# A change to a kernel

A Trainium2 kernel in raw Bass. Each change is traced through the code before it is run; then its result is given, and at the end why.

## The inputs

From the reference program:

~~~python
D_MODEL = 1024
BATCH = 1
SEQ = 256
DEPTH = 1
N_HEADS = 8
HEAD_DIM = 64
ATTN_WIDTH = N_HEADS * HEAD_DIM
ATTN_SCALE = HEAD_DIM ** -0.5
IDX_HEADS = 8
IDX_DIM = 64
IDX_SCALE = (IDX_HEADS ** -0.5) * (IDX_DIM ** -0.5)
TOPK_MAX = 256
Q_BLOCK = 128
CONV_CH = 512
CONV_WIDTH = 31
N_BRANCH = 2
N_BUCKETS = 32
MAX_DISTANCE = 128
N_EXPERTS = 32
TOP_K_EXPERTS = 4
D_EXPERT = 1024
SWIGLU_LIMIT = 7.0
SWIGLU_ALPHA = 1.702
PLE_DIM = 256
LN_EPS = 1e-5
DEEPNORM_ALPHA = (2 * DEPTH) ** 0.25
DEEPNORM_BETA = (8 * DEPTH) ** -0.25
IN_SPLITS = [ATTN_WIDTH, ATTN_WIDTH, ATTN_WIDTH, IDX_HEADS * IDX_DIM, IDX_DIM, IDX_HEADS,
             2 * CONV_CH, D_MODEL, D_MODEL]
IN_COLS = sum(IN_SPLITS)
kernel_name = "hybrid_dsa_conformer_moe_block"
_drawn_inputs = setup_inputs
def setup_inputs(seed: int = 0) -> dict:
    key = jax.random.key(seed)
    ks = jax.random.split(key, 26)
    f32 = jnp.float32
    def nrm(k, shape, fan_in, scale=1.0):
        return jax.random.normal(k, shape, f32) * (scale * fan_in ** -0.5)
    def small(k, shape, s=0.02):
        return jax.random.normal(k, shape, f32) * s
    L = DEPTH
    return {
        "x": jax.random.normal(ks[0], (BATCH, SEQ, D_MODEL), f32),
        "p": jax.random.normal(ks[1], (DEPTH, BATCH, SEQ, PLE_DIM), f32),
        "w_in": nrm(ks[2], (L, D_MODEL, IN_COLS), D_MODEL),
        "b_in": small(ks[3], (L, IN_COLS)),
        "w_o_attn": nrm(ks[4], (L, ATTN_WIDTH, D_MODEL), ATTN_WIDTH),
        "w_dw": nrm(ks[5], (L, CONV_WIDTH, CONV_CH), CONV_WIDTH),
        "b_dw": small(ks[6], (L, CONV_CH)),
        "conv_ln_g": 1.0 + small(ks[7], (L, CONV_CH)),
        "conv_ln_b": small(ks[8], (L, CONV_CH)),
        "w_o_conv": nrm(ks[9], (L, CONV_CH, D_MODEL), CONV_CH),
        "w_out": nrm(ks[10], (L, D_MODEL, D_MODEL), D_MODEL, DEEPNORM_BETA),
        "ln1_g": 1.0 + small(ks[11], (L, D_MODEL)),
        "ln1_b": small(ks[12], (L, D_MODEL)),
        "w_router": nrm(ks[13], (L, D_MODEL, N_EXPERTS), D_MODEL),
        "b_router": small(ks[14], (L, N_EXPERTS), 0.01),
        "w_gate_up": nrm(ks[15], (L, N_EXPERTS, D_MODEL, 2 * D_EXPERT), D_MODEL),
        "b_gate_up": small(ks[16], (L, N_EXPERTS, 2 * D_EXPERT)),
        "w_down": nrm(ks[17], (L, N_EXPERTS, D_EXPERT, D_MODEL), D_EXPERT, DEEPNORM_BETA),
        "b_down": small(ks[18], (L, N_EXPERTS, D_MODEL)),
        "w_ple_gate": nrm(ks[19], (L, D_MODEL, D_MODEL), D_MODEL),
        "w_ple_proj": nrm(ks[20], (L, PLE_DIM, D_MODEL), PLE_DIM, DEEPNORM_BETA),
        "ln2_g": 1.0 + small(ks[21], (L, D_MODEL)),
        "ln2_b": small(ks[22], (L, D_MODEL)),
        "rel_bias": small(ks[23], (N_BUCKETS, N_HEADS), 0.5),
    }
def setup_inputs(seed=0):
    import zlib
    import numpy as np
    out = dict(_drawn_inputs(seed))
    spreads = {}
    factors = {'b_dw': 3.281,
     'conv_ln_g': 4.217,
     'conv_ln_b': 4.547,
     'b_router': 3.382,
     'b_gate_up': 8.0,
     'b_down': 6.627,
     'ln2_g': 2.748,
     'ln2_b': 2.828}
    for name, (base, spread) in spreads.items():
        noise = np.random.default_rng([zlib.crc32(name.encode()), seed]).standard_normal(out[name].shape)
        drawn = base * np.exp(spread * noise) if base else spread * noise
        out[name] = __import__('jax').numpy.asarray(drawn.astype(out[name].dtype))
    for name, factor in factors.items():
        out[name] = (out[name] * factor).astype(out[name].dtype)
    return out
~~~

## The kernel

This version passes the check below. Parts that the changes do not touch are left out, as marked.

~~~python
import concourse.bass as bass
from concourse import mybir
from contextlib import ExitStack
import math
import numpy as np
D, S, P = 1024, 256, 128
NT = S // P
KD = D // P
H, HD = 8, 64
TOPK = min(256, S // 4)
IDX_SCALE = (8 ** -0.5) * (64 ** -0.5)
CW, CC = 31, 512
TAPS = 6
assert (CW - 1) % TAPS == 0
NB = 32
NE, TOPE = 32, 4
PD = 256
CAP = 64
WIDE = 2 * CAP
# ... lines 20 to 22 left out
NEG = -1.0e30
BELOW = -3.0e38
TAKEN = -3.4e38
NOT_THERE = 3.4e38
NMORE = (S - WIDE) // CAP
# ... lines 28 to 33 stand in the diff
ES = 11
SLOT = 2048
PAIR = 2 * SLOT
VK = 256 + 72
FRONT = ([("in", QI0, 256), ("in", QI0 + 256, 256), ("in", V0, VK), ("in", KI0, 0)]
# ... lines 39 to 53 left out
def further_passes():
    return np.stack([np.repeat(WIDE + CAP * np.arange(NMORE), NE), np.tile(np.arange(NE), NMORE)], axis=1).astype(np.float32)
# ... lines 56 to 58 left out
    def up(self, k=1):
        self.n += k
        return self.n
def program(nc, x, xT, pT, w_in, consts1, consts2, b_in, w_oa, w_oc, w_out,
            w_gu, w_dn, b_dn, w_pg, w_pp, ln2g, ln2b, relb, out, table):
    F32, I32 = mybir.dt.float32, mybir.dt.int32
    ALU, ACT, AX = mybir.AluOpType, mybir.ActivationFunctionType, mybir.AxisListType
    ctx = ExitStack()
    with ctx:
        def sb(name, shape, dt=F32):
# ... lines 69 to 75 stand in the diff
            return arena[:, at:at + n]
        x1 = view(0, 2048).rearrange("p (t d) -> p t d", t=NT)
        x_sb = x1
        SC = 2048
# ... lines 80 to 92 left out
        spare_row = view(SC + 2048, SLOT)
        XT = view(SC, 1024).rearrange("p (k q c) -> p k q c", k=KD, q=2)
        ysb = view(SC + 1024, 512)
        h_gate, h_up, sg = (view(SC + 2048 + 512 * j, 512) for j in range(3))
        gt, up, act = h_gate, h_up, h_gate
# ... lines 98 to 106 left out
        ring = view(RING, NS * SLOT).rearrange("p (n s) -> p n s", n=NS)
        EX = RING + NS * SLOT
# ... lines 109 to 131 left out
        ident, upper, ones = view(o, P), view(o + 2 * P, P), view(o + 3 * P, P)
# ... lines 133 to 143 left out
        ln1_col = view(o, 2 * KD)
# ... lines 145 to 155 left out
        assert o + 88 >= EX + 5 * PAIR + 512 + NE + 51 + 784 + S
        mv = view(o + 88, 4).rearrange("p (t h) -> p t h", t=NT)
        rstd = view(o + 92, 2)
        epsc = view(o + 94, 1)
        o += 95
        NEP = NE + 2
        mask = view(o, NT * NEP).rearrange("p (t e) -> p t e", t=NT)
        gate = view(o + 68, NT * NEP).rearrange("p (t e) -> p t e", t=NT)
        slot1 = view(o + 136, NT * NEP).rearrange("p (t e) -> p t e", t=NT)
        rl = view(o + 204, NT * NE).rearrange("p (t e) -> p t e", t=NT)
        o += 268
        selg = view(o, 512).rearrange("p (q t h c) -> p q t h c", q=2, t=NT, h=2)
        need = view(o + 512, 1)[0:MORE, :]
        place = view(o + 513, LIST)[0:MORE, :]
# ... lines 170 to 176 stand in the diff
        picked = sb("picked", [P, NT, NE])
        more = sb("more", [1, LIST + 1], I32)
        wide = sb("wide", [1, NE], I32)
        total = [[bank[2 * t + n] for n in range(2)] for t in range(NT)]
# ... lines 181 to 184 left out
        arrived = [sem(f"slot{i}_arrived") for i in range(NS)]
# ... lines 186 to 194 left out
        v_chain = sem("v_chain")
# ... lines 196 to 218 left out
        rl_done, rl_shift, rl_exp = sem("rl_done"), sem("rl_shift"), sem("rl_exp")
        mask_ready, cum_done, more_ready = sem("mask_ready"), sem("cum_done"), sem("more_ready")
        rank_done, list_done = sem("rank_done"), sem("list_done")
        wide_ready = sem("wide_ready")
# ... lines 223 to 228 stand in the diff
        g2_out = sem("g2_out")
        gu_done = sem("gu_done")
        h_out = sem("h_out")
        t_done, t_read = sem("t_done"), sem("t_read")
# ... lines 233 to 243 left out
        def wslot(i):
            return ring[:, (i + 1) % NS, :]
        def front_slot(i, size):
            return view(RING + (i + 1) % NS * SLOT, size)
# ... lines 248 to 256 left out
        def wait_chunk(eng, i):
            eng.wait_ge(arrived[i % NS], 16 * (i // NS + (i % NS not in (0, 1, 3))))
# ... lines 259 to 278 left out
        slots, slot_no, last_in = list(range(ES)), [], []
        for n in range(NMP + CPE):
            i = slots.pop(0)
            last_in.append(max([m for m in range(n) if slot_no[m] == i], default=-1))
            slot_no.append(i)
            if n != PP:
                slots.append(i)
        def place_of(n):
            return ((NF - NS + 1) // 2 % (NS // 2) + slot_no[n]) % ES
# ... lines 288 to 294 left out
        for n in range(NMP + CPE):
            if n == SPARE:
                arrival.append(None)
            elif n - 1 in JOINED:
# ... lines 299 to 308 left out
        def load_pair(sp, n, e, c, piece=None):
            if n == SPARE:
                for to, at in ((spare_row, slice(SLOT, PAIR)), (slot_of(n)[:, 0:SLOT], slice(0, SLOT))):
# ... lines 312 to 320 left out
            if n == NG - 1:
                for half, done in enumerate((e_in[slot_no[n]], last_down_in)):
                    at = slice(half * SLOT, (half + 1) * SLOT)
# ... lines 324 to 358 left out
            return bank[4 * t + j][:, 0:256]
        def gather(pe, b=4, ks=range(KD)):
            for k in ks:
                for t in range(NT):
                    mm = pe.matmul(bank[b + k // 4][:, (k % 4) * P:(k % 4 + 1) * P], x1[:, t, k * P:(k + 1) * P],
                                   sel[:, t, :, :], start=(t == 0), stop=(t == NT - 1))
                if k % 4 == 3:
                    mm.then_inc(gath_done, 1)
        def first_bank(j):
            return bank[(2, 7, 3, 3)[j]]
        def first_gather(pe, t, ks):
            for k in ks:
                if t == 1 and k in (0, 2, 4):
# ... lines 372 to 377 stand in the diff
            for t in range(NT):
                mm = pe.transpose(to[:, t * P:(t + 1) * P], of[:, t].rearrange("p h c -> p (h c)"), ident)
            return mm
        def product(pe, to, rows, w, first, last):
            for half in range(2):
                mm = pe.matmul(to[half * CAP:(half + 1) * CAP, :], rows, w[:, half * 512:(half + 1) * 512],
                               start=first, stop=last)
            return mm
        def turn(pe, rows, to, js=range(4)):
            for j in js:
                mm = pe.transpose(to[:, j * P:(j + 1) * P], rows[:, j * P:(j + 1) * P], ident)
            return mm
        def down_rows(a, i, r):
            at = r * P + i * CAP
            return a[:, at:at + CAP]
        def combine(pe, q, first=False, last=False, done=None, rows=ysb, ts=range(NT)):
            for t in ts:
                for n in range(2):
                    a = n * CAP
                    mm = pe.matmul(total[t][n][:, :], G2[q][a:a + CAP, t * P:(t + 1) * P], rows[a:a + CAP, :],
# ... lines 398 to 401 left out
        def bias_of(e, g, f, n):
            at = g * 8 + f
            return bgu[:, bass.ds(e, 1), at:at + n].rearrange("p e f -> p (e f)").unsqueeze(2).to_broadcast([P, n, CAP])
        def by_bias(a, n):
            return a.rearrange("p (f c) -> p f c", f=n)
        def swiglu(v, e, b, of_gate, of_up, gt, up, to, two, n=None):
# ... lines 408 to 412 left out
            nc.vector.tensor_tensor(by_bias(gt, 8), by_bias(of_gate[:, :], 8), bias_of(e, 0, 0, 8), ALU.add).then_inc(sw_step, 1)
# ... lines 414 to 416 left out
            for j in range(2):
                at = slice(256 * j, 256 * j + 256)
                i = nc.vector.tensor_tensor(by_bias(up[:, at], 4), by_bias(of_up[:, at], 4), bias_of(e, 1, 4 * j, 4), ALU.add)
# ... lines 420 to 422 left out
                elif two:
# ... lines 424 to 432 left out
                nc.vector.scalar_tensor_tensor(up[:, at], up[:, at], 1.0, gt[:, at], ALU.add, ALU.mult
# ... lines 434 to 436 left out
                nc.vector.tensor_tensor(to[:, at], up[:, at], sg[:, at], ALU.mult).then_inc(act_ready, 1 + 2 * skip * j)
        def last_swiglu(v, e):
            r = e * 2
            v.wait_ge(t_done, e * 7 + 2)
            nc.vector.tensor_tensor(by_bias(gt, 8), by_bias(gate_turned[:, :], 8), bias_of(e, 0, 0, 8), ALU.add).then_inc(sw_step, 1)
# ... lines 442 to 445 left out
            nc.vector.tensor_tensor(sg, sg, gt, ALU.mult).then_inc(sw_step, 11)
            v.wait_ge(sw_step, r * 6 + 12)
            v.wait_ge(t_done, e * 7 + 3)
            for j in range(4):
                at = slice(P * j, P * j + P)
                i = nc.vector.scalar_tensor_tensor(by_bias(up[:, at], 2), by_bias(up_turned[:, at], 2), 1.0,
                                                   bias_of(e, 1, 2 * j, 2), ALU.add, ALU.add)
# ... lines 453 to 455 left out
                elif j == 3:
# ... lines 457 to 463 left out
                nc.vector.tensor_tensor(act[:, at], up[:, at], sg[:, at], ALU.mult).then_inc(act_ready, 1)
# ... lines 465 to 468 left out
        def one_hot(v, first):
            nc.vector.tensor_tensor(sel[:, :, :, :],
                                    iota_c[:, 0:CAP].unsqueeze(1).unsqueeze(1).to_broadcast([P, NT, 2, CAP]),
                                    slot1[:, :, bass.ds(first, 2)].unsqueeze(3).to_broadcast([P, NT, 2, CAP]),
                                    ALU.is_equal).then_inc(sel_ready, 1)
        def first_one_hot(v, t, done):
            nc.vector.tensor_tensor(sel[:, t, :, :], iota_c[:, 0:CAP].unsqueeze(1).to_broadcast([P, 2, CAP]),
                                    slot1[:, t, 0:2].unsqueeze(2).to_broadcast([P, 2, CAP]),
                                    ALU.is_equal).then_inc(done, 1)
        def gates_by_slot(v, first, n0):
            v.wait_ge(sel_ready, n0)
            for q in range(2):
                for t in range(NT):
                    nc.vector.tensor_tensor(
                        selg[:, q, t, :, :], sel[:, t, q:q + 1, :].to_broadcast([P, 2, CAP]),
                        gate[:, t, bass.ds(first + q, 1)].unsqueeze(2).to_broadcast([P, 2, CAP]),
                        ALU.mult).then_inc(selg_ready if (q, t) == (1, 1) else selg_part, 1)
# ... lines 486 to 488 left out
        def select_second(v, e, q):
            v.wait_ge(sgt_done, e + 1)
            nc.vector.tensor_tensor(sel_b, iota_c[:, CAP:WIDE].unsqueeze(1).to_broadcast([P, NT, CAP]),
                                    slot1[:, :, bass.ds(e, 1)].to_broadcast([P, NT, CAP]),
                                    ALU.is_equal).then_inc(selb_ready, 1)
            v.wait_ge(selb_ready, 3 * e + 1)
            nc.vector.tensor_scalar(slot1[:, :, bass.ds(e, 1)], slot1[:, :, bass.ds(e, 1)], float(CAP),
                                    None, ALU.subtract).then_inc(selb_ready, 1)
            for t in range(NT):
                nc.vector.tensor_tensor(
                    selg[:, q, t, :, :], sel_b[:, t, :].unsqueeze(1).to_broadcast([P, 2, CAP]),
                    gate[:, t, bass.ds(e, 1)].unsqueeze(2).to_broadcast([P, 2, CAP]),
                    ALU.mult).then_inc(selg_part if t == 0 else selb_ready, 1)
        def xt_part(a, k, of):
            return a.activation(XT[:, k, :, :].rearrange("p q c -> p (q c)"), of[:, (k % 4) * P:(k % 4 + 1) * P], ACT.Identity,
                                bias=ln1_col[:, KD + k:KD + k + 1], scale=ln1_col[:, k:k + 1])
        def xt_out(a, n, b0=4, whole=(True, True)):
            for b in range(2):
                a.wait_ge(gath_done, (n - 2) * 2 + (b + 4))
                if not whole[b]:
                    for k in range(4 * b, 4 * b + 4):
                        i = xt_part(a, k, bank[b0 + b])
                    i.then_inc(xt_half if b == 0 else xt_ready, 1)
                    continue
                a.activation(XT[:, 4 * b:4 * b + 4, :, :], bank[b0 + b][:, :].rearrange("p (k q c) -> p k q c", k=4, q=2),
                             ACT.Identity).then_inc(xt_half if b == 0 else xt_ready, 1)
# ... lines 515 to 518 left out
        with nc.Block() as block:
            @block.sync
            def _(sp):
# ... lines 522 to 532 left out
                for i in range(2, NF):
# ... lines 534 to 536 left out
                    if i >= NS:
                        sp.wait_ge(*front_used(i - NS))
# ... lines 539 to 542 left out
                    if flat is w_in:
                        sp.dma_start(front_slot(i, size).rearrange("p (q m) -> p q m", q=4),
                                     runs.rearrange("(q p m) -> p q m", q=4, p=P)).then_inc(arrived[i % NS], 16)
                    else:
                        sp.dma_start(wslot(i)[:, 0:size], runs.rearrange("(p m) -> p m", p=P)
                                     ).then_inc(arrived[i % NS], 16)
# ... lines 549 to 566 left out
                for n in range(2):
                    sp.dma_start(ysb[n * CAP:n * CAP + NE, :], b_dn[:, n * 512:(n + 1) * 512]).then_inc(bias_rows, 16)
# ... lines 569 to 607 left out
            def _(g):
                n = Tally()
                g.memset(ident, 0.0).then_inc(consts, 1)
                g.memset(upper, 1.0).then_inc(consts, 1)
# ... lines 612 to 614 left out
                g.memset(mask[:, :, :], 0.0).then_inc(consts, 1)
                g.memset(gate[:, :, :], 0.0).then_inc(consts, 1)
                g.memset(slot1[:, :, :], 0.0).then_inc(consts, 1)
                g.iota(iota_c, [[1, WIDE]], base=1, channel_multiplier=0,
# ... lines 619 to 622 left out
                g.affine_select(out=ident, in_=ident, compare_op=ALU.not_equal, fill=1.0, base=0,
                                pattern=[[-1, P]], channel_multiplier=1).then_inc(consts, 1)
                g.affine_select(out=upper, in_=upper, compare_op=ALU.is_gt, fill=0.0, base=0,
# ... lines 626 to 638 left out
                for h in range(0, H, 2):
                    g.tensor_tensor(bias[:, h:h + 2, :], bias[:, h:h + 2, :],
                                    amask.unsqueeze(1).to_broadcast([P, 2, 3 * P]), ALU.add).then_inc(bias_masked, 2)
# ... lines 642 to 645 left out
            def _(pe):
# ... lines 647 to 688 left out
                for t in range(NT):
                    mm = pe.transpose(bank[5][:, t * P:(t + 1) * P], ki_rows[:, t, :], ident)
# ... lines 691 to 741 left out
                def turn_probs(h):
                    if h >= 2:
                        pe.wait_ge(pt_out, h - 1)
                    for j, at in enumerate((0, P, 2 * P)):
                        mm = pe.transpose(bank[4 + h % 2][:, j * P:(j + 1) * P], logit[:, h, at:at + P], ident)
# ... lines 747 to 758 left out
                pe.matmul(bank[7][:, 0:2 * NE], ones, route_sum[:, :], start=True, stop=True).then_inc(sums_done, 1)
# ... lines 760 to 800 left out
                def turn_res(t, j):
# ... lines 802 to 804 left out
                    for k in range(2):
                        mm = pe.transpose(turn_bank(t, j)[:, k * P:(k + 1) * P],
                                          res[:, t, (2 * j + k) * P:(2 * j + k + 1) * P], ident)
# ... lines 808 to 830 left out
                pe.matmul(bank[6][:, 0:NE], upper, mask[:, 0, 0:NE], start=True, stop=True).then_inc(cum_done, 1)
# ... lines 832 to 834 left out
                pe.wait_ge(sel_half, 1)
                pe.matmul(bank[6][:, NE:2 * NE], ones, mask[:, 0, 0:NE], start=True, stop=False)
                pe.wait_ge(res_ready, 8)
                first_gather(pe, 0, range(2))
# ... lines 839 to 845 stand in the diff
                    for t in range(NT):
                        mm = pe.matmul(bank[5][j * NE:(j + 1) * NE, 0:1], mask[:, t, 0:NE], ones[:, 0:1],
                                       start=(t == 0), stop=(t == NT - 1))
                mm.then_inc(cum_done, 1)
                pe.wait_ge(sel_ready, 1)
# ... lines 851 to 855 left out
                def rank_further():
                    pe.matmul(bank[6][0:MORE, RANK:RANK + 1], upper[0:MORE, 0:MORE], need, start=True, stop=True
# ... lines 858 to 867 left out
                def row_of(e, k, w):
                    return spare_row if (e, k) == (0, 7) else w[:, k % 2 * SLOT:(k % 2 + 1) * SLOT]
# ... lines 870 to 876 left out
                def use_gate_up(e, q, weights, wait_xt=False, ends=False):
                    def part(k, g, w):
                        return product(pe, (gate_sum, up_sum)[g], XT[:, k, q, :], w[:, g * 1024:(g + 1) * 1024],
                                       k == 0, k == KD - 1)
                    for k in range(KD - 2):
                        if k % 2 == 0:
                            w = weights(k // 2)
                        if wait_xt and k == 1:
                            first_gather(pe, 1, range(2, 4))
# ... lines 886 to 892 stand in the diff
                        of = w[:, k % 2 * SLOT:(k % 2 + 1) * SLOT]
                        part(k, 0, of)
                        mm = part(k, 1, of)
                        if k % 2 == 1:
                            mm.then_inc(chunk_used, 1)
                        elif wait_xt:
# ... lines 899 to 904 left out
                    if wait_xt:
                        pe.wait_ge(xt_ready, 1)
                    for g in range(2):
                        if g and ends:
                            pe.wait_ge(last_up_in[0], 16)
                        mm = part(KD - 2, g, w[:, 0:SLOT])
# ... lines 911 to 915 left out
                        part(KD - 1, g, spare_row if wait_xt else w[:, SLOT:PAIR]).then_inc(gu_done, 1)
# ... lines 917 to 931 left out
                def first_round(e, q, weights, ks):
                    for k in ks:
# ... lines 934 to 936 left out
                        for g, to in enumerate((gate_sum, up_sum)):
                            product(pe, to, XT[:, k, q, :], w[:, g * 1024:(g + 1) * 1024], k == 0, False)
                def by_moved_row(to, rows, w):
                    for half, of in enumerate((spare_row_moved, w[:, 1536:2048])):
                        mm = pe.matmul(to[half * CAP:(half + 1) * CAP, :], rows, of, start=False, stop=True)
                    return mm
                def use_gate_up_twice(e, q, weights, ahead):
                    for k in range(KD):
# ... lines 945 to 955 left out
                        if k >= ahead:
                            for g, to in enumerate((gate_sum, up_sum)):
                                if (e, k, g) == (0, KD - 1, 1):
                                    mm = by_moved_row(to, XT[:, k, q, :], w)
                                else:
                                    mm = product(pe, to, XT[:, k, q, :], w[:, g * 1024:(g + 1) * 1024], k == 0, k == KD - 1)
# ... lines 962 to 967 left out
                def use_down(e, weights, begins=False, ends=False):
                    pe.wait_ge(sig_in, e * 2 + 2)
                    for i in range(2):
                        w = weights(4 + i)
                        for r in range(4):
# ... lines 973 to 976 left out
                            elif i == 0 and r % 2 == 0:
# ... lines 978 to 985 left out
                def use_down_twice(e, weights):
                    if e % 2 == 1 and e < NE - 1:
                        pe.wait_ge(xt_ready, e // 2 + 2)
# ... lines 989 to 1010 left out
                def next_gather(e):
                    pe.wait_ge(sel_ready, e // 2 + 2)
# ... lines 1013 to 1019 left out
                def turn_bias(to):
                    pe.wait_ge(bias_gates, 1)
                    for t in range(NT):
                        mm = pe.transpose(to[:, t * P:(t + 1) * P], gate_rows[:, t, :], ident)
# ... lines 1024 to 1035 left out
                def spread_gains(e):
                    b = WHOLE.index(e)
                    for j, to in enumerate((gate_sum, up_sum)):
                        if j:
                            pe.wait_ge(g2_out, e + 2)
                        for k in range(4):
                            at = j * KD + 4 * b + k
                            mm = pe.matmul(to[:, k * P:(k + 1) * P], ln1_col[:, at:at + 1].to_broadcast([P, P]), ident,
# ... lines 1044 to 1050 left out
                def one_round(e):
# ... lines 1052 to 1070 left out
                    elif 1 < e < NE - 1:
# ... lines 1072 to 1080 left out
                        pe.wait_ge(g2_out, e + 2)
                def two_rounds(e):
                    q = e % 2
                    weights = lambda c: pair(load_no(e, c))
                    if e and q == 0:
# ... lines 1086 to 1091 stand in the diff
                    if e == 0:
                        rank_further()
                        list_further()
                        pe.wait_ge(more_out, 1)
                        turn_bias(gate_turned)
                        pe.wait_ge(xt_ready, 1)
# ... lines 1098 to 1103 left out
                    for k in range(KD):
                        for t in range(NT):
                            mm = pe.matmul(gate_turned[:, k * CAP:(k + 1) * CAP], x1[:, t, k * P:(k + 1) * P],
# ... lines 1107 to 1122 left out
                    for t in range(NT):
                        mm = pe.transpose(gate_sum[:, t * P:(t + 1) * P],
                                          selg[:, q, t].rearrange("p h c -> p (h c)"), ident)
# ... lines 1126 to 1140 left out
                for e in range(NE):
                    if e % 2 == 0:
                        if e:
                            pe.wait_ge(xt_ready, e // 2 + 1)
# ... lines 1145 to 1155 left out
                for t in range(NT):
                    for n in range(2):
                        pe.wait_ge(h_ready, 2 * t + n + 1)
                        for k in range(4 * n, 4 * n + 4):
                            mm = pe.transpose(bank[4 + 2 * t + n][:, (k % 4) * P:(k % 4 + 1) * P],
                                              h_sb[:, t, k * P:(k + 1) * P], ident)
# ... lines 1162 to 1180 left out
                with pe.Fori(0, n_more) as r:
# ... lines 1182 to 1187 left out
                    pe.wait_ge(sel_ready, r + (NE // 2 + 1))
# ... lines 1189 to 1191 left out
                    pe.wait_ge(xt_ready, r + (NE // 2 + 1))
# ... lines 1193 to 1200 left out
                for t in range(NT):
                    for n in range(2):
                        pe.matmul(total[t][n][:, :], ident, gate[:, 0, NE:NE + 1].to_broadcast([P, 512]),
# ... lines 1204 to 1207 left out
            def _(a):
# ... lines 1209 to 1231 left out
                a.dma_start(table.rearrange("(r c) h i -> (c h) r i", c=NC),
                            tab_sb.unsqueeze(1).to_broadcast([P, P // NC, S + P])).then_inc(tab_out, 16)
# ... lines 1234 to 1281 left out
                def root(t):
                    a.wait_ge(var1, t + 1)
                    a.activation(rstd[:, t:t + 1], mv[:, t, 1:2], ACT.Sqrt, bias=epsc).then_inc(std1, 1)
# ... lines 1285 to 1288 left out
                                 ).then_inc(rt_out, 1)
                root(0)
                for t in range(NT):
                    for j in range(4):
                        turned(t, j)
# ... lines 1294 to 1301 stand in the diff
                    a.wait_ge(gath_done, j + 1)
                    for k in ((2, 3), range(4, KD))[j - 1]:
                        xt_part(a, k, first_bank(k // 2)).then_inc(xt_half if k < KD - 1 else xt_ready, 1)
                a.activation(stats4[:, 0, 0, 0:1], epsc, ACT.Sigmoid)
                top = nc.cur_bb
                flag = a.alloc_register("act_two_rounds")
                def gates_out(e, q, of):
                    a.wait_ge(sgt_done, e + 1)
                    a.activation(G2[q], of[:, 0:S], ACT.Identity).then_inc(g2_out, 1)
                def sums_out(e):
                    a.wait_ge(gu_done, e * 2 + 1)
# ... lines 1313 to 1348 left out
                def two_rounds(e):
# ... lines 1350 to 1359 left out
                    for b in range(2):
# ... lines 1361 to 1363 left out
                        else:
                            for k in range(4):
                                at = 4 * b + k
                                i = a.activation(XT_b[:, at, :], of[:, k, :], ACT.Identity,
                                                 bias=ln1_col[:, KD + at:KD + at + 1], scale=ln1_col[:, at:at + 1])
# ... lines 1369 to 1419 left out
                for t in range(NT):
# ... lines 1421 to 1424 left out
                    a.activation(rstd[:, t:t + 1], mv[:, t, 1:2], ACT.Sqrt, bias=epsc).then_inc(std2, 1)
            @block.vector
            def _(v):
# ... lines 1428 to 1432 left out
                nc.vector.tensor_copy(relb_copies.rearrange("b (c h) -> b c h", h=H),
                                      relb_sb[:, :].unsqueeze(1).to_broadcast([NB, NC, H])).then_inc(first_ready, 1)
                v.wait_ge(small_in, 16)
                nc.vector.tensor_scalar(bq, bT_sb[:, 4:8], 0.125, None, ALU.mult).then_inc(first_ready, 1)
                for t in range(NT):
                    v.wait_ge(v_done, t + 1)
                    nc.vector.tensor_copy(ki_rows[:, t, :].rearrange("p (h d) -> p h d", h=2),
                                          bank[6 + t][:, 256:320].unsqueeze(1).to_broadcast([P, 2, 64])).then_inc(ki_rows_out, 1)
                    nc.vector.tensor_tensor(wsc[:, t, :], bank[6 + t][:, 320:VK], bwi, ALU.add).then_inc(v_chain, 1)
                v.wait_ge(v_chain, c.up(2))
                nc.vector.tensor_scalar(wsc, wsc, IDX_SCALE, None, ALU.mult).then_inc(wi_out, 1)
                v.wait_ge(late_in, 32)
                for t in range(NT):
                    nc.vector.tensor_tensor(v_sb[:, t, 0:256], bank[6 + t][:, 0:256], vb[:, 0:256], ALU.add).then_inc(v_out, 1)
                v.wait_ge(wi_out, 1)
                for h in range(H):
                    v.wait_ge(relu_out, h + 1)
                    for t, (lo, n) in enumerate(((0, P), (P, S))):
                        if h == 0:
                            i = nc.vector.tensor_scalar(score[:, lo:lo + n], relu[:, 0, lo:lo + n],
                                                        wsc[:, t, 0:1], None, ALU.mult)
                        else:
                            v.wait_ge(relu_used, 2 * h - 1 + t)
                            i = nc.vector.scalar_tensor_tensor(score[:, lo:lo + n], relu[:, h % 2, lo:lo + n],
                                                               wsc[:, t, h:h + 1], score[:, lo:lo + n],
                                                               ALU.mult, ALU.add)
# ... lines 1459 to 1471 left out
                nc.vector.tensor_scalar(amask[TOPK:P, 0:P], rest[TOPK:P, 0:P], -3.2e38, NEG, ALU.is_gt, ALU.mult
                                        ).then_inc(chosen, 1)
                nc.vector.tensor_scalar(amask[:, P:3 * P], rest[:, P:3 * P], -3.2e38, NEG, ALU.is_gt, ALU.mult
                                        ).then_inc(chosen, 1)
                v.wait_ge(tab_ready, 1)
                nc.vector.tensor_tensor(route_bias, wr_sb[:, :, :],
                                        ln1_col[:, KD:2 * KD].unsqueeze(2).to_broadcast([P, KD, NE]), ALU.mult
                                        ).then_inc(v_chain, 1)
                v.wait_ge(v_chain, c.up())
                nc.vector.tensor_tensor(wr_sb[:, :, :], wr_sb[:, :, :],
                                        ln1_col[:, 0:KD].unsqueeze(2).to_broadcast([P, KD, NE]), ALU.mult
                                        ).then_inc(v_chain, 1)
                v.wait_ge(v_chain, c.up())
                nc.vector.tensor_reduce(route_sum[:, 0:NE], wr_sb[:, :, :].rearrange("p k e -> p e k"), AX.X, ALU.add
                                        ).then_inc(sums_ready, 1)
                nc.vector.tensor_reduce(route_sum[:, NE:2 * NE], route_bias.rearrange("p k e -> p e k"), AX.X, ALU.add
                                        ).then_inc(sums_ready, 1)
                for t in range(NT):
                    v.wait_ge(v_done, t + 3)
                    nc.vector.tensor_tensor(v_sb[:, t, 256:512], bank[6 + t][:, 0:256], vb[:, 256:512], ALU.add).then_inc(v_out, 1)
                for h in range(H):
                    v.wait_ge(bias_masked, h + 1)
                    v.wait_ge(lg_done, h + 1)
                    nc.vector.tensor_tensor(logit[:, h, :], bank[4 + h % 4][:, 0:3 * P], bias[:, h, :], ALU.add
                                            ).then_inc(lg_out, 1)
                v.wait_ge(lg_out, 8)
                for t, (lo, n) in enumerate(((0, P), (P, S))):
                    nc.vector.tensor_reduce(mx[:, t, :], logit[:, :, lo:lo + n], AX.X, ALU.max).then_inc(v_chain, 1)
# ... lines 1500 to 1505 stand in the diff
                    nc.vector.tensor_tensor(u_sb[:, at, CW - 1:U], cy[:, at, :], cg[:, at, :], ALU.mult).then_inc(v_chain, 1)
                    v.wait_ge(v_chain, c.up())
                    for a in (2 * half, 2 * half + 1):
                        nc.vector.tensor_scalar(cy[:, a, :], u_sb[:, a, 0:S], dw[:, a, 0:1], cv[:, 0, a:a + 1],
                                                ALU.mult, ALU.add).then_inc(v_chain, 1)
                    c.up(2)
                    base = c.n
                    with v.Fori(0, (CW - 1) // TAPS) as i:
                        for k in range(TAPS):
                            j = i * TAPS + (k + 1)
                            for a in (2 * half, 2 * half + 1):
                                v.wait_ge(v_chain, i * (2 * TAPS) + (base - 1 + a % 2 + 2 * k))
                                nc.vector.scalar_tensor_tensor(cy[:, a, :], u_sb[:, a, bass.ds(j, S)],
                                                               dw[:, a, bass.ds(j, 1)], cy[:, a, :],
                                                               ALU.mult, ALU.add).then_inc(v_chain, 1)
                    v.wait_ge(v_chain, c.up(2 * (CW - 1)))
                    if half == 0:
# ... lines 1523 to 1525 left out
                        for t, (lo, n) in enumerate(((0, P), (P, S))):
                            nc.vector.tensor_tensor(logit[:, :, lo:lo + n], logit[:, :, lo:lo + n],
                                                    ssum[:, t, :].unsqueeze(2).to_broadcast([P, H, n]), ALU.mult
                                                    ).then_inc(probs_ready, 1)
                def sum_channels(of, done):
                    nc.vector.tensor_tensor(ch_pair, of[:, 0:2, :], of[:, 2:4, :], ALU.add).then_inc(v_chain, 1)
                    v.wait_ge(v_chain, c.up())
                    nc.vector.tensor_tensor(ch_sum, ch_pair[:, 0, :], ch_pair[:, 1, :], ALU.add).then_inc(done, 1)
                v.wait_ge(sums_done, 1)
                nc.vector.tensor_scalar(route_sum[:, 0:NE], bank[7][:, 0:NE], -1.0, None, ALU.mult).then_inc(v_chain, 1)
                nc.vector.tensor_tensor(route_sum[:, NE:2 * NE], bank[7][:, NE:2 * NE], br, ALU.add).then_inc(v_chain, 1)
# ... lines 1537 to 1539 left out
                nc.vector.tensor_scalar(mean, bank[7][:, 0:S], 1.0 / CC, None, ALU.mult).then_inc(mean_out, 1)
                v.wait_ge(mean_out, 1)
                nc.vector.tensor_tensor(cy[:, :, :], cy[:, :, :], mean.unsqueeze(1).to_broadcast([P, 4, S]),
                                        ALU.subtract).then_inc(centred, 1)
                v.wait_ge(centred, 1)
                nc.vector.tensor_tensor(cg[:, :, :], cy[:, :, :], cy[:, :, :], ALU.mult).then_inc(v_chain, 1)
                v.wait_ge(v_chain, c.up())
                sum_channels(cg, sq_ready)
                def merge(n):
                    v.wait_ge(y_done, n + 1)
                    b = bank[n % 4][:, 0:S]
                    if n < 8:
                        nc.vector.tensor_tensor(merged[:, n, :], b, sga[:, n, :], ALU.mult).then_inc(y_out, 1)
                    else:
                        m = n - 8
                        nc.vector.tensor_tensor(sgc[:, m, :], b, sgc[:, m, :], ALU.mult).then_inc(y_out, 1)
                        v.wait_ge(y_out, n + 1)
                        nc.vector.tensor_tensor(merged[:, m, :], merged[:, m, :], sgc[:, m, :], ALU.add
# ... lines 1558 to 1561 left out
                nc.vector.tensor_tensor(cy[:, :, :], cy[:, :, :], std.unsqueeze(1).to_broadcast([P, 4, S]),
                                        ALU.mult).then_inc(v_chain, 1)
                v.wait_ge(v_chain, c.up())
                for a in range(4):
                    nc.vector.tensor_scalar(cy[:, a, :], cy[:, a, :], cv[:, 1, a:a + 1], cv[:, 2, a:a + 1],
                                            ALU.mult, ALU.add).then_inc(norm_ready, 1)
                for n in range(8):
                    merge(n)
                    if n == 3:
                        v.wait_ge(csig_ready, 1)
                        v.wait_ge(norm_ready, 4)
                        nc.vector.tensor_tensor(cy[:, :, :], cy[:, :, :], cg[:, :, :], ALU.mult).then_inc(conv_ready, 1)
# ... lines 1574 to 1576 left out
                def residual(t, j):
                    at = slice(j * 256, (j + 1) * 256)
                    v.wait_ge(mix_done, 1 if t == 0 else 2 + j)
                    nc.vector.scalar_tensor_tensor(res[:, t, at], x_sb[:, t, at], ALPHA, mix_bank(t, j),
                                                   ALU.mult, ALU.add).then_inc(res_ready, 1)
# ... lines 1582 to 1584 left out
                def moments(t):
                    v.wait_ge(v_chain, c.n)
                    nc.vector.bn_aggr(mv[:, t, :], stats4[:, t, :, :]).then_inc(var1, 1)
                    v.wait_ge(var1, t + 1)
                def normalise(t, j, n):
                    at = slice(j * 256, (j + n) * 256)
                    v.wait_ge(rt_done, 4 * t + j + n)
                    nc.vector.tensor_scalar(x1[:, t, at], res[:, t, at], mv[:, t, 0:1], rstd[:, t:t + 1],
                                            ALU.subtract, ALU.mult).then_inc(x1_ready, 1)
                def one_over(t):
                    v.wait_ge(std1, t + 1)
# ... lines 1596 to 1606 stand in the diff
                    v.wait_ge(v_chain, c.up())
                    nc.vector.memset(top8[:, t, TOPE:8], NOT_THERE).then_inc(v_chain, 1)
                    v.wait_ge(v_chain, c.up())
                    nc.vector.match_replace(picked[:, t, :], top8[:, t, :], rl[:, t, :], TAKEN).then_inc(v_chain, 1)
                    v.wait_ge(v_chain, c.up())
                    nc.vector.tensor_scalar(mask[:, t, 0:NE], picked[:, t, :], TAKEN, None, ALU.is_equal
                                            ).then_inc(mask_ready, 1)
                def late_shift(t):
                    nc.vector.tensor_scalar(rl[:, t, :], rl[:, t, :], top8[:, t, 0:1], None, ALU.subtract
# ... lines 1616 to 1621 left out
                normalise(0, 2, 2)
                residual(1, 0)
                residual(1, 1)
                pick(0)
# ... lines 1626 to 1632 stand in the diff
                v.wait_ge(mask_ready, 1)
                slots(0)
                first_one_hot(v, 0, sel_half)
                residual(1, 3)
                moments(1)
                one_over(1)
                pick(1)
# ... lines 1640 to 1651 stand in the diff
                v.wait_ge(rl_exp, 1)
                nc.vector.tensor_tensor(gate[:, :, 0:NE], rl[:, :, :], mask[:, :, 0:NE], ALU.mult).then_inc(v_chain, 1)
                v.wait_ge(v_chain, c.up())
                nc.vector.tensor_reduce(rstd[:, 0:2], gate[:, :, 0:NE], AX.X, ALU.add).then_inc(v_chain, 1)
                v.wait_ge(v_chain, c.up())
                nc.vector.reciprocal(rstd[:, 0:2], rstd[:, 0:2]).then_inc(v_chain, 1)
                v.wait_ge(v_chain, c.up())
                nc.vector.tensor_tensor(gate[:, :, 0:NE], gate[:, :, 0:NE],
                                        rstd[:, 0:2].unsqueeze(2).to_broadcast([P, NT, NE]), ALU.mult
# ... lines 1661 to 1666 left out
                nc.vector.tensor_scalar(place, iota_e[0:MORE, 0:LIST], bank[6][0:MORE, RANK:RANK + 1], need, ALU.is_equal, ALU.mult
                                        ).then_inc(more_ready, 1)
                v.wait_ge(zeroed, 1)
                nc.vector.tensor_copy(gate_rows.rearrange("p t (h c) -> p t h c", h=2)[:, :, :, 0:NE],
                                      gate[:, :, 0:NE].unsqueeze(2).to_broadcast([P, NT, 2, NE])).then_inc(bias_gates, 1)
# ... lines 1672 to 1680 left out
                def take_gains(e):
                    if e in WHOLE:
# ... lines 1683 to 1685 left out
                        for t in range(NT):
                            nc.vector.tensor_tensor(x1[:, t, at], x1[:, t, at], gate_sum[:, :], ALU.mult).then_inc(x1_scaled, 1)
                        v.wait_ge(gains_spread, 2 * b + 2)
                        for t in range(NT):
                            v.wait_ge(x1_scaled, 2 * b + 1 + t)
                            nc.vector.tensor_tensor(x1[:, t, at], x1[:, t, at], up_sum[:, :], ALU.add).then_inc(x1_whole, 1)
# ... lines 1692 to 1719 left out
                with v.Fori(0, n_more) as r:
# ... lines 1721 to 1723 left out
                    nc.vector.tensor_scalar(slot1[:, :, bass.ds(e, 1)], slot1[:, :, bass.ds(e, 1)], float(CAP),
# ... lines 1725 to 1738 left out
                for n in range(2 * NT):
                    t, at = n // 2, slice((n % 2) * 512, (n % 2 + 1) * 512)
                    v.wait_ge(comb_done, n + 1)
                    nc.vector.scalar_tensor_tensor(h_sb[:, t, at].rearrange("p (r m) -> p r m", r=4),
                                                   x1[:, t, at].rearrange("p (r m) -> p r m", r=4), ALPHA,
                                                   in_rows(total[t][n % 2][:, :], 4),
                                                   ALU.mult, ALU.add).then_inc(h_ready, 1)
                c = Tally()
                for t in range(NT):
                    for j in range(4):
# ... lines 1749 to 1751 left out
                        nc.vector.tensor_tensor(pge[:, t, at], pge[:, t, at], pple[:, t, at], ALU.mult).then_inc(t_chain, 1)
                        v.wait_ge(t_chain, c.up())
                        v.wait_ge(h_ready, 2 * t + j // 2 + 1)
                        nc.vector.tensor_tensor(pge[:, t, at].rearrange("p (m r) -> p m r", r=4),
                                                pge[:, t, at].rearrange("p (m r) -> p m r", r=4),
                                                by_rows(h_sb[:, t, j // 2 * 512:(j // 2 + 1) * 512], 4)[:, j % 2 * 64:(j % 2 + 1) * 64, :],
                                                ALU.add).then_inc(t_chain, 1)
# ... lines 1759 to 1762 left out
                    nc.vector.bn_aggr(mv[:, t, :], stats4[:, t, :, :]).then_inc(var2, 1)
                    v.wait_ge(var2, t + 1)
                    v.wait_ge(ln_in, 32)
                    for j in range(2):
                        at = slice(j * 512, (j + 1) * 512)
                        nc.vector.scalar_tensor_tensor(pge[:, t, at], pge[:, t, at], mv[:, t, 0:1], lng2[:, at],
                                                       ALU.subtract, ALU.mult).then_inc(t_chain, 1)
                        if j == 0:
                            v.wait_ge(std2, t + 1)
                            nc.vector.reciprocal(rstd[:, t:t + 1], rstd[:, t:t + 1]).then_inc(t_chain, 1)
                            c.up()
                        v.wait_ge(t_chain, c.up())
                        nc.vector.scalar_tensor_tensor(pge[:, t, at], pge[:, t, at], rstd[:, t:t + 1], lnb2[:, at],
                                                       ALU.mult, ALU.add).then_inc(out_ready, 1)
# ... lines 1777 to 1840 left out
~~~

## The check

Each version is built for the chip and then run in the instruction-level simulator with its race detector on. The run must end, and the outputs must be finite and agree with the reference within bounds. A version can fail by a data race, a semaphore race, a deadlock, NaN or inf, wrong values, a read of memory that it has not written, or a refusal by the build. The simulator fills memory that was never written with NaN and refuses most reads of bytes that still belong to an earlier tile.

## Change 1, to the kernel above

~~~diff
--- before.py
+++ after.py
@@ -28,6 +28,7 @@
 MORE = NMORE * NE
 LIST = NT * P * TOPE // CAP
 RANK = 3 * NE + LIST + 1
+MARK = 1024.0
 Q0, K0, V0, QI0 = 0, 512, 1024, 1536
 KI0, WI0, CA0, CG0, GA0, GC0, IN_COLS = 2048, 2112, 2120, 2632, 3144, 4168, 5192
 NS = 12
@@ -69,7 +70,7 @@
             return ctx.enter_context(nc.sbuf_tensor(name, shape, dt))
         def sem(name):
             return ctx.enter_context(nc.semaphore(name))
-        ARENA = 31800 + NS * SLOT
+        ARENA = 31932 + NS * SLOT
         arena = sb("arena", [P, ARENA])
         bank = [ctx.enter_context(nc.psum_tensor(f"bank{i}", [P, 512], F32)) for i in range(8)]
         def view(at, n):
@@ -170,7 +171,8 @@
         iota_c = view(o + 529, WIDE)
         stats4 = view(o + 657, 48).rearrange("p (t a b) -> p t a b", t=NT, a=4)
         pT_sb = view(o + 705, 512).rearrange("p (k t) -> p k t", k=2)
-        assert o + 1217 <= ARENA
+        upper_marked, mean_scaled = view(o + 1217, P), view(o + 1345, NT)
+        assert o + 1347 <= ARENA
         sel = sb("sel", [P, 4 * CAP])[:, :].rearrange("p (t q c) -> p t q c", t=NT, q=2)
         route_sum = sb("route_sum", [P, 2 * NE])
         route_bias = view(EX + 20224, KD * NE).rearrange("p (k e) -> p k e", k=KD)
@@ -223,6 +225,7 @@
         sel_ready, selg_ready, selg_part = sem("sel_ready"), sem("selg_ready"), sem("selg_part")
         selb_ready = sem("selb_ready")
         gath_done, xt_half, xt_ready = sem("gath_done"), sem("xt_half"), sem("xt_ready")
+        xt_first = sem("xt_first")
         zeroed, bias_rows, bias_gates = sem("zeroed"), sem("bias_rows"), sem("bias_gates")
         bias_turned, bias_ready = sem("bias_turned"), sem("bias_ready")
         sgt_done = sem("sgt_done")
@@ -372,6 +375,8 @@
                     pe.wait_ge(x1_ready, 3 + k // 2)
                 mm = pe.matmul(first_bank(k // 2)[:, (k % 4) * P:(k % 4 + 1) * P], x1[:, t, k * P:(k + 1) * P],
                                sel[:, t, :, :], start=(t == 0 and k in (0, 2, 4)), stop=(t == 1 and k in (1, 3, 7)))
+                if t == 1 and k == 0:
+                    mm.then_inc(cum_done, 1)
                 if t == 1 and k in (1, 3, 7):
                     mm.then_inc(gath_done, 1)
         def turn_gates(pe, of, to=up_turned):
@@ -839,7 +844,7 @@
                 route(1, range(6, KD))
                 first_gather(pe, 0, range(2, KD))
                 pe.wait_ge(mask_ready, 2)
-                pe.matmul(bank[6][:, NE:2 * NE], upper, mask[:, 1, 0:NE], start=False, stop=True).then_inc(cum_done, 1)
+                pe.matmul(bank[6][:, NE:2 * NE], upper_marked, mask[:, 1, 0:NE], start=False, stop=True).then_inc(cum_done, 1)
                 for t in range(NT):
                     pe.matmul(bank[4][0:1, 0:NE], ones[:, 0:1], mask[:, t, 0:NE], start=(t == 0), stop=(t == NT - 1))
                 for j in range(NMORE):
@@ -886,7 +891,9 @@
                         if wait_xt and k == 3:
                             first_gather(pe, 1, range(4, KD))
                             rank_further()
-                        if wait_xt:
+                        if wait_xt and k == 0:
+                            pe.wait_ge(xt_first, 1)
+                        elif wait_xt:
                             pe.wait_ge(xt_half, k + 1)
                         if wait_xt and k == 5:
                             first_gates()
@@ -1086,6 +1093,7 @@
                         turn_gates(pe, selg[:, 0]).then_inc(sgt_done, 1)
                     if e == 0:
                         first_gather(pe, 1, range(2, KD))
+                        pe.wait_ge(xt_first, 1)
                         pe.wait_ge(xt_half, 4)
                         first_gates()
                     embedded(e)
@@ -1294,8 +1302,7 @@
                 root(1)
                 a.wait_ge(late_in, 32)
                 a.wait_ge(gath_done, 1)
-                for k in (0, 1):
-                    xt_part(a, k, first_bank(0)).then_inc(xt_half, 1)
+                xt_part(a, 1, first_bank(0)).then_inc(xt_half, 2)
                 a.wait_ge(rl_shift, 2)
                 a.activation(rl[:, :, :], rl[:, :, :], ACT.Exp).then_inc(rl_exp, 1)
                 for j in range(1, 3):
@@ -1500,6 +1507,8 @@
                     v.wait_ge(v_chain, c.up())
                     nc.vector.tensor_scalar(mx[:, t, :], mx[:, t, :], -1.0, None, ALU.mult).then_inc(max_ready, 1)
                 v.wait_ge(consts, 12)
+                nc.vector.scalar_tensor_tensor(upper_marked, ident, -MARK, upper, ALU.mult, ALU.add).then_inc(v_chain, 1)
+                v.wait_ge(v_chain, c.up())
                 for half in range(2):
                     at = slice(2 * half, 2 * half + 2)
                     v.wait_ge(tile_out, 16 + 4 * half)
@@ -1596,11 +1605,13 @@
                     nc.vector.reciprocal(rstd[:, t:t + 1], rstd[:, t:t + 1]).then_inc(v_chain, 1)
                     v.wait_ge(v_chain, c.up())
                 def pick(t):
+                    nc.vector.tensor_tensor(mean_scaled[:, t:t + 1], mv[:, t, 0:1], rstd[:, t:t + 1], ALU.mult).then_inc(v_chain, 1)
+                    v.wait_ge(v_chain, c.up())
+                    nc.vector.scalar_tensor_tensor(rl[:, t, :], route_sum[:, 0:NE], mean_scaled[:, t:t + 1],
+                                                   route_sum[:, NE:2 * NE], ALU.mult, ALU.add).then_inc(v_chain, 1)
+                    v.wait_ge(v_chain, c.up())
                     v.wait_ge(rl_done, t + 1)
-                    nc.vector.scalar_tensor_tensor(rl[:, t, :], route_sum[:, 0:NE], mv[:, t, 0:1], bank[t][:, 0:NE],
-                                                   ALU.mult, ALU.add).then_inc(v_chain, 1)
-                    v.wait_ge(v_chain, c.up())
-                    nc.vector.scalar_tensor_tensor(rl[:, t, :], rl[:, t, :], rstd[:, t:t + 1], route_sum[:, NE:2 * NE],
+                    nc.vector.scalar_tensor_tensor(rl[:, t, :], bank[t][:, 0:NE], rstd[:, t:t + 1], rl[:, t, :],
                                                    ALU.mult, ALU.add).then_inc(v_chain, 1)
                     v.wait_ge(v_chain, c.up())
                     nc.vector.max(top8[:, t, :], rl[:, t, :]).then_inc(v_chain, 1)
@@ -1626,7 +1637,7 @@
                 late_shift(0)
                 residual(1, 2)
                 def slots(t):
-                    nc.vector.scalar_tensor_tensor(slot1[:, t, 0:NE], bank[6][:, t * NE:(t + 1) * NE], 1.0,
+                    nc.vector.scalar_tensor_tensor(slot1[:, t, 0:NE], bank[6][:, t * NE:(t + 1) * NE], 1.0 + MARK * t,
                                                    mask[:, t, 0:NE], ALU.add, ALU.mult).then_inc(v_chain, 1)
                     v.wait_ge(v_chain, c.up())
                 v.wait_ge(cum_done, 1)
@@ -1640,12 +1651,17 @@
                 normalise(1, 0, 1)
                 v.wait_ge(cum_done, 2)
                 v.wait_ge(mask_ready, 2)
-                slots(1)
-                first_one_hot(v, 1, sel_ready)
+                nc.vector.scalar_tensor_tensor(sel[:, 1, :, :], bank[6][:, NE:NE + 2].unsqueeze(2).to_broadcast([P, 2, CAP]), 1.0 + MARK,
+                                               iota_c[:, 0:CAP].unsqueeze(1).to_broadcast([P, 2, CAP]),
+                                               ALU.add, ALU.is_equal).then_inc(sel_ready, 1)
                 v.wait_ge(cum_done, 3)
                 nc.vector.tensor_scalar(wide[:, :], bank[4][0:1, 0:NE], float(CAP), None, ALU.is_gt
                                         ).then_inc(wide_ready, 1)
                 nc.vector.tensor_tensor(need, bank[5][0:MORE, 0:1], above, ALU.is_gt).then_inc(more_ready, 1)
+                v.wait_ge(cum_done, 4)
+                nc.vector.tensor_scalar(XT[:, 0, :, :].rearrange("p q c -> p (q c)"), first_bank(0)[:, 0:P], ln1_col[:, 0:1],
+                                        ln1_col[:, KD:KD + 1], ALU.mult, ALU.add).then_inc(xt_first, 1)
+                slots(1)
                 normalise(1, 1, 1)
                 late_shift(1)
                 normalise(1, 2, 2)
~~~

### Trace

1. The diff, in order.
- `MARK = 1024.0`, a new constant.
- `ARENA` grows from 31800 to 31932 plus the ring.
- New views `upper_marked` (128 floats) and `mean_scaled` (2), with the assert moved to `o + 1347`.
- New semaphore `xt_first`.
- `first_gather`: the (t=1, k=0) matmul increments `cum_done`.
- The bank 6 matmul for t=1 takes `upper_marked` as stationary operand.
- `use_gate_up`: k=0 waits `xt_first`, not `xt_half` 1. `two_rounds` at e=0 gains that wait.
- ScalarE drops `xt_part` k=0; k=1 increments `xt_half` by 2.
- VectorE builds `upper_marked` after `consts` 12.
- `pick` folds the mean term before `rl_done`.
- `slots(t)` adds `1.0 + MARK * t`.
- The second one-hot reads bank 6 directly; VectorE writes `XT[:, 0]` from `first_bank(0)` after `cum_done` 4; `slots(1)` moves below it.

2. Space. 31932 - 31800 = 132 floats against the 130 needed, so the assert still holds if it held before. In bytes, the arena is (31932 + 24576) * 4 = 226032 per partition. `sel` 1024, `route_sum` 256, `picked` 256, `more` 68 and `wide` 128 bring it to 227764, against 224 KiB = 229376. Further allocations may stand in lines 181 to 184, which are left out, so the total cannot be formed; growth is 528 bytes.

3. Does the mark give the right ranks? Bank 6 columns NE:2NE receive `ones`·mask0 and then upper_marked·mask1, where `upper_marked` is `ident * -MARK + upper`. A token with mask 1 gets rank - 1024; one with mask 0 gets rank. Adding 1025 gives rank + 1 or rank + 1025. Against `iota_c[:, 0:CAP]`, which is 1..64, only masked tokens can match. `slots(1)` computes (rank - 1024 + 1025) * 1 = rank + 1, and 0 elsewhere. `slots(0)` adds 1.0 as before. All the integers are small and exact in fp32. The values hold.

4. Is `upper_marked` written before its read? VectorE writes it before the convolution and waits with `v.wait_ge(v_chain, c.up())`. PE reads it after `pe.wait_ge(mask_ready, 2)`, whose increments come later in VectorE's waited chain. `base = c.n` comes after the extra `c.up()`, so the loop's thresholds shift with it.

5. `pick`. Old: (S*mean + bank)*rstd + R. New: bank*rstd + (S*mean*rstd + R). Same algebra. `mean_scaled` reads `rstd` after `one_over`'s waited reciprocal (`one_over(1)` is printed before `pick(1)`; the t=0 call is left out). Each new step has one increment and one `c.up()`. Each has at most one PSUM input, the limit for VectorE.

6. Does moving `slots(1)` expose bank 6 to `rank_further`? That matmul writes bank 6. In `use_gate_up` it is issued at k=3, after `first_gather(pe, 1, range(2, 4))`, which waits `x1_ready` 3 + 1 = 4; in `two_rounds` it also follows the t=1 gather. The fourth increment should be `normalise(1, 1, 1)`: t=0 appears to give two, `normalise(1, 0, 1)` the third. It stands after `slots(1)` and its `v_chain` wait, so the read is over.

7. Deadlock at `cum_done` 4? Increments are: first rank, second rank, histogram, then gather (t=1, k=0). That gather needs `sel_ready` 1, given by the fused one-hot, and `x1_ready` 3, from `normalise(1, 0, 1)`. Both precede VectorE's wait. The call for k in 0..1 lies in lines 851 to 855, left out; ScalarE's old `gath_done` 1 wait needs it there or nearby. No printed line closes a cycle.

8. `xt_half`. ScalarE k=1 adds 2, k=2 makes 3, k=3 makes 4. PE at k=1 waits 2, at k=2 waits 3. At k=0 it waits `xt_first`, and `two_rounds` waits both. Totals are unchanged. The new XT write computes scale * bank + bias as `xt_part` did, with `ln1_col[:, 0:1]` and `ln1_col[:, KD:KD + 1]`, already used by VectorE in the route sums.

9. What shares the bank with that new read? `first_bank(j)` is `(2, 7, 3, 3)[j]` and is called with `k // 2`, so k=0 and k=1 both go to bank 2, at columns 0:128 and 128:256. PE's t=1 sequence is: k=0 into bank 2 with `if t == 1 and k == 0: mm.then_inc(cum_done, 1)`, then k=1 into bank 2 with `gath_done`. Only k in (0, 2, 4) waits on `x1_ready`, so nothing holds k=1.

10. Could that order PE against VectorE? After k=0 completes, VectorE passes `v.wait_ge(cum_done, 4)` and reads `first_bank(0)[:, 0:P]`, all 128 partitions of bank 2. PE is then streaming k=1 into bank 2 on all four quadrants. No line makes VectorE wait for `gath_done` 1 or PE wait for `xt_first` before k=1. The bytes are disjoint, but the Trainium skill's PSUM page says that two engines on one bank and quadrant collide even at disjoint columns, and that the hardware raises an error without arbitrating. Before the change the first read of bank 2 waited for `gath_done` 1, after both matmuls.

11. A second pair: ScalarE's `xt_part(a, 1, first_bank(0))` reads bank 2 after `gath_done` 1, and nothing orders it with VectorE's read of bank 2. The same PSUM page counts reads against reads between those engines. Earlier one engine made both reads.

12. Is disjointness by bank respected elsewhere? PE does `pe.wait_ge(sel_half, 1)` before writing bank 6 columns NE:2NE, after `slots(0)` has read columns 0:NE. `gath_done` is raised only at k=1, 3, 7, each the end of a bank. Those orderings fit a check made by bank; the new read breaks the pattern.

13. Weighing. The mark arithmetic, counts and moved `slots(1)` hold. The fault is VectorE's read of bank 2 against PE's k=1 write, and then against ScalarE's read, with no ordering by any printed line. The overlap comes directly after the increment. The forecast is a PSUM bank conflict, reported as a data race. The remaining doubt is whether the detector works by bank or by bytes, with a smaller doubt over the unseen space total.

Verdict before the run: it fails with a data race (chance of passing: 30 in 100).

### Result

The version failed with a data race.

~~~text
PsumBankConflict: PSUM bank conflict (core 0): DVE READ(bank2) and the earlier PE WRITE(bank2) both use PSUM bank 2, partitions 0-31, and nothing orders them: the earlier instruction is PE instruction #590 and engine DVE is only synchronized with PE instructions through #589.
Prior Instruction I-1310 :  PE Matmult out=[dt.float32@bank2_set+128:[[512, 128], [1, 128]]] in=[dt.float32@sel_set+128:[[256, 128], [1, 128]], dt.float32@arena_set+1152:[[56508, 128], [1, 128]]] start_tensor_calc=False stop_tensor_calc=True tile_size=(128, 128) tile_position=(0, 0)  update:S[gath_done]++1
Current Instruction I-12675 : DVE TensorScalarPtr wait:S[cum_done]>=4 out=[dt.float32@arena_set+2048:[[56508, 128], [1, 128]]] in=[dt.float32@bank2_set:[[512, 128], [1, 128]], dt.float32@arena_set+53843:[[56508, 128], [1, 1]], dt.float32@arena_set+53851:[[56508, 128], [1, 1]]] op0=AluOpType.mult reverse0=False op1=AluOpType.add reverse1=False apply_transpose=False is_tensor_scalar_addr=False is_scalar_tensor_tensor=False is_tensor_tensor_scan=False negate_second_output=False  update:S[xt_first]++1
~~~

## Trying a fix

Step 10 found it: PE #590 is the k=1 matmul, which raises `gath_done`; `cum_done` 4 comes from #589, k=0. VectorE's read must wait for `gath_done` 1. Step 11's pair then needs ScalarE to wait for `xt_first`. The early increment serves nothing further.

~~~diff
--- before.py
+++ after.py
@@ -376,6 +376,4 @@
                 mm = pe.matmul(first_bank(k // 2)[:, (k % 4) * P:(k % 4 + 1) * P], x1[:, t, k * P:(k + 1) * P],
                                sel[:, t, :, :], start=(t == 0 and k in (0, 2, 4)), stop=(t == 1 and k in (1, 3, 7)))
-                if t == 1 and k == 0:
-                    mm.then_inc(cum_done, 1)
                 if t == 1 and k in (1, 3, 7):
                     mm.then_inc(gath_done, 1)
@@ -1303,4 +1301,5 @@
                 a.wait_ge(late_in, 32)
                 a.wait_ge(gath_done, 1)
+                a.wait_ge(xt_first, 1)
                 xt_part(a, 1, first_bank(0)).then_inc(xt_half, 2)
                 a.wait_ge(rl_shift, 2)
@@ -1659,5 +1658,5 @@
                                         ).then_inc(wide_ready, 1)
                 nc.vector.tensor_tensor(need, bank[5][0:MORE, 0:1], above, ALU.is_gt).then_inc(more_ready, 1)
-                v.wait_ge(cum_done, 4)
+                v.wait_ge(gath_done, 1)
                 nc.vector.tensor_scalar(XT[:, 0, :, :].rearrange("p q c -> p (q c)"), first_bank(0)[:, 0:P], ln1_col[:, 0:1],
                                         ln1_col[:, KD:KD + 1], ALU.mult, ALU.add).then_inc(xt_first, 1)
~~~

Bank 2 is now written by both matmuls, read by VectorE, then by ScalarE, in that order. PE's later work waits for `xt_first` and `xt_half`. Before it raises `xt_first`, VectorE needs PE, and of ScalarE only work that stands ahead of its new wait (`root(1)` for `std1` 2, and the `rt_out` increments that PE waits for), and `rl_shift` 2 follows on VectorE, so no printed cycle forms. No space is added. The remaining risk is a hidden conflict of the moved `slots(1)`, or of VectorE's write to `XT` over an area whose earlier users are not printed. Chance of passing: 82 in 100.

The patched version passed the check.

The pass confirms that the two waits order the k=1 write and the two reads of bank 2 without a deadlock or a second fault in the check; the patched version was not run on a chip. It cures the fault and keeps VectorE's share of `XT`. It gives up VectorE's start before the k=1 matmul ends and any overlap of the two reads. VectorE could instead have waited for `xt_half` 2, reading after ScalarE. Neither wait was tested alone.

## Why change 1 failed

The rule that decides is one bank and quadrant, not one set of bytes; the Trainium skill's PSUM page gives it, for a write beside a read and for two reads by VectorE and ScalarE alike. Before the change, ScalarE made both reads after `gath_done` 1, which the k=1 matmul raises.

The fault is real on a chip: that page says that such accesses, where they overlap in time, raise a collision error, mostly with wrong data read, even at disjoint columns (this kernel was not run on a chip).

The trace in hindsight. The forecast was right. Steps 9 and 10 decided it, and both hold. A recount agrees: 31932 + 24576 = 56508 floats, the row length in the message. Step 7 rested on left-out lines for the gather call, and step 6 on a guess that t=0 gives two `x1_ready`. The result settles step 13's doubt: the detector works by bank. The build and the run up to that read also show that space and `cum_done` 4 were no obstacle. Step 11's second pair was likewise unordered by any printed line, though the failing run stopped before reporting it; in the patched version ScalarE's wait for `xt_first` orders it.

To carry over. When a consumer is moved to an earlier semaphore in a chain of matmuls, check whether the next matmuls write the same PSUM bank and quadrant, and whether another engine reads it too with nothing to order the two; disjoint columns do not separate them.
